# A change to a kernel

A Trainium2 kernel in raw Bass. Each change is traced through the code before it is run; then its result is given, and at the end why.

## The inputs

From the reference program:

~~~python
D_MODEL = 1024
BATCH = 1
SEQ = 1024
DEPTH = 1
DEC_BATCH = 8
DEC_SEQ = 4
PAST_LEN = 1024
PAGE_SIZE = 128
HEAD_DIM = 64
NSA_HEADS = 8
NSA_GROUPS = 2
NSA_HPG = NSA_HEADS // NSA_GROUPS
RET_HEADS = 4
RET_DK = 64
RET_DV = 64
MEM_HEADS = 4
N_MEM = 256
CMP_BLK = 32
CMP_STRIDE = 16
CMP_HID = 256
SLC_BLK = 64
N_SEL = 16
WINDOW = 512
Q_BLK = 128
RET_CHUNK = 128
N_EXPERTS = 32
TOP_K = 4
D_FF = 1024
SWIGLU_LIMIT = 7.0
SWIGLU_ALPHA = 1.702
MOE_BLK = 128
EPS = 1e-6
NEG = -1e30
BIG = 1e9
ROPE_BASE = 10000.0
SLC_RATIO = SLC_BLK // CMP_STRIDE
CMP_OVL = CMP_BLK // CMP_STRIDE - 1
NSA_Q_COLS = NSA_HEADS * HEAD_DIM
NSA_KV_COLS = 2 * NSA_GROUPS * HEAD_DIM
NSA_GATE_COLS = 3 * NSA_HEADS
RET_QK_COLS = RET_HEADS * RET_DK
RET_V_COLS = RET_HEADS * RET_DV
MEM_Q_COLS = MEM_HEADS * HEAD_DIM
SPLIT_SIZES = (NSA_Q_COLS, NSA_KV_COLS, NSA_KV_COLS, NSA_KV_COLS, NSA_GATE_COLS,
               RET_QK_COLS, RET_QK_COLS, RET_V_COLS, RET_V_COLS, MEM_Q_COLS)
~~~

The reference program's inputs, by name, type and shape:

~~~text
x_prompt: float32 [1, 1024, 1024]
x_sample: float32 [8, 4, 1024]
mem_prompt: float32 [1, 256, 1024]
cache_cmp_kv: float32 [1, 80, 128, 2, 2, 64]
cache_slc_kv: float32 [1, 80, 128, 2, 2, 64]
cache_win_kv: float32 [1, 8, 512, 2, 2, 64]
state_ret: float32 [1, 8, 4, 64, 64]
cache_mem_kv: float32 [1, 8, 256, 2, 4, 64]
page_table: int32 [8, 8]
norm1_g: float32 [1, 1024]
w_in: float32 [1, 1024, 2584]
q_norm_g: float32 [1, 64]
k_norm_cmp_g: float32 [1, 64]
k_norm_slc_g: float32 [1, 64]
k_norm_win_g: float32 [1, 64]
cmp_pe_k: float32 [1, 32, 64]
cmp_w1_k: float32 [1, 2048, 256]
cmp_w2_k: float32 [1, 256, 64]
cmp_pe_v: float32 [1, 32, 64]
cmp_w1_v: float32 [1, 2048, 256]
cmp_w2_v: float32 [1, 256, 64]
ret_norm_g: float32 [1, 64]
mem_norm_g: float32 [1, 1024]
w_mem_kv: float32 [1, 1024, 512]
mem_q_norm_g: float32 [1, 64]
mem_k_norm_g: float32 [1, 64]
w_out: float32 [1, 1024, 1024]
norm2_g: float32 [1, 1024]
w_router: float32 [1, 1024, 32]
b_router: float32 [1, 32]
w_up: float32 [1, 32, 1024, 2048]
b_up: float32 [1, 32, 2048]
w_down: float32 [1, 32, 1024, 1024]
b_down: float32 [1, 32, 1024]
~~~

## The kernel

This version passes the check below. Parts that the changes do not touch are left out, as marked.

~~~python
import concourse.bass as bass
from concourse import mybir
from contextlib import ExitStack
ALU = mybir.AluOpType
ACT = mybir.ActivationFunctionType
AX = mybir.AxisListType
F32 = mybir.dt.float32
BF16 = mybir.dt.bfloat16
I32 = mybir.dt.int32
P = 128
D = 1024
KC = D // P
S = 1024
PT = S // P
DB, QS = 8, 4
SR = DB * QS
T = S + SR
NT = PT + 1
HD = 64
G, HPG = 2, 4
# ... lines 21 to 23 left out
CQ, CKC, CKS, CKW, CGT, CRQ, CRK, CRV, CRG, CMQ = 0, 512, 768, 1024, 1280, 1304, 1560, 1816, 2072, 2328
EPS = 1e-6
NEG = -1e30
NCMP = 63
# ... lines 28 to 31 left out
NE, TOPK, FF = 32, 4, 1024
ALPHA, LIMIT = 1.702, 7.0
CAP = 176
WIDTHS = tuple(max(min(CAP, 180 - 4 * r), 168 - 2 * r, P) for r in range(NE))
NWIDE = sum(w > P for w in WIDTHS)
OB = 128
OB_MAX = -(-(T - P) // OB)
NOB = max(min((T * TOPK - n) // OB, n * OB_MAX) for n in range(1, NE + 1))
NG = -(-CAP // 32)
PAD = 32 * NG
TROWS = -(-(T + PAD) // 256) * 256
def shape_tables():
# ... lines 44 to 63 left out
    dn = p[None, None, :] - p[:, None, None]
# ... lines 65 to 75 left out
    for pair in range(2):
# ... lines 77 to 82 left out
    dn = a[None, :] - a[:, None]
    ds = np.zeros((P, 4, SR))
# ... lines 85 to 98 left out
    tok, gc = (p // 32) * QS + rq, (p % 32) // QS
# ... lines 100 to 108 left out
    at, packed = {}, []
# ... lines 110 to 119 left out
    tok = np.full((P, NT), T, np.int32)
# ... lines 121 to 128 left out
def rows(t):
    return SR if t == PT else P
def bc(ap, n):
    return ap.unsqueeze(2).broadcast_to([ap.shape[0], ap.shape[1], n])
def phase_project(nc, k):
    i, o, at, C = k.i, k.o, k.at, k.C
# ... lines 135 to 139 left out
    with ExitStack() as ctx:
        sb = lambda n, s, d=F32: ctx.enter_context(nc.sbuf_tensor(n, s, d))
        ps = lambda n, s, d=F32: ctx.enter_context(nc.psum_tensor(n, s, d))
        sem = k.sem
# ... lines 144 to 254 left out
        def _(pe):
            ident = C[:, at["ident"]]
# ... lines 257 to 421 left out
        def _(dve):
            n_dc = [0]
            def link(ins):
                n_dc[0] += 1
                ins.then_inc(s_dc, 1)
                dve.wait_ge(s_dc, n_dc[0])
# ... lines 428 to 440 left out
            def norm(t):
# ... lines 442 to 470 left out
                src = zz[:R, CRQ:CRQ + 512].rearrange("p (h x) -> p h x", x=32)
# ... lines 472 to 483 left out
            def retention(t):
# ... lines 485 to 488 left out
                for pair in range(2):
                    ins = nc.vector.scalar_tensor_tensor(out=Rst[:, pair, :], in0=Rst[:, pair, :],
# ... lines 491 to 508 left out
def phase_compress(nc, k):
    i, o, at, C, B = k.i, k.o, k.at, k.C, k.B
# ... lines 511 to 514 left out
    with ExitStack() as ctx:
        sb = lambda n, s, d=F32: ctx.enter_context(nc.sbuf_tensor(n, s, d))
        ps = lambda n, s, d=F32: ctx.enter_context(nc.psum_tensor(n, s, d))
        sem = k.sem
# ... lines 519 to 555 left out
        def load_pages(eng, gi, pool):
            b0, nb = SRC[gi]
            for b in range(nb):
                for pg in range(PAGES):
# ... lines 560 to 563 left out
                    src = i["cache_cmp_kv"][0, bass.ds(page, 1)].rearrange("o (m r) k g d -> (o m) r (k g) d", r=2)
                    h = 64 * (pg % 2)
                    dst = x2[h:h + 64, b, pg // 2].rearrange("p a (r d) -> p r a d", r=2)
# ... lines 567 to 621 left out
        def _(pe):
            ident = C[:, at["ident"]]
# ... lines 624 to 688 left out
            def link(ins):
                n_dc[0] += 1
                ins.then_inc(s_dc, 1)
                dve.wait_ge(s_dc, n_dc[0])
# ... lines 693 to 719 left out
def phase_prompt(nc, k):
    i, o, at, C, B = k.i, k.o, k.at, k.C, k.B
    wide = lambda x: UNITS[x][1] >= 4 and UNITS[x][0] in ("L", "W")
    win = lambda qt: list(range(max(0, qt - 4), qt + 1))
    UNITS = []
# ... lines 725 to 750 left out
    NPT, LAG = 4, 2
# ... lines 752 to 756 left out
    with ExitStack() as ctx:
        sb = lambda n, s, d=F32: ctx.enter_context(nc.sbuf_tensor(n, s, d))
        ps = lambda n, s, d=F32: ctx.enter_context(nc.psum_tensor(n, s, d))
        sem = k.sem
# ... lines 761 to 772 left out
        s_sc, s_nm, s_ex, s_p = sem("scores_done"), sem("neg_max_ready"), sem("exp_done"), sem("p_scaled")
        s_t, s_te = sem("p_transposed"), sem("pT_evicted")
        s_pv, s_o = sem("value_step_done"), sem("attn_out_copied")
        s_dc, s_out, s_z = sem("prompt_dve_chain"), sem("ret_state_stored"), sem("zero_ready")
# ... lines 777 to 782 left out
        def _(sp):
            sp.dma_start(o["ret_p"].rearrange("l b (i a) d e -> (l b a d) i e", a=2), k.Rst[:]).then_inc(s_out, 16)
            sp.dma_start(k.slot_dram.rearrange("e (r s) w -> (e r) (s w)", r=4), i["empty_slots"].rearrange("e (r s) w -> (e r) (s w)", r=4)).then_inc(s_out, 16)
            sp.wait_ge(s_z, 1)
            for rows_dram in (k.acc_dram, k.h_dram):
                sp.dma_start(rows_dram[T:T + PAD, :].rearrange("(b p) d -> p b d", p=PAD // 2),
                             zero[:PAD // 2].unsqueeze(1).broadcast_to([PAD // 2, 2, D])).then_inc(s_out, 16)
            sp.wait_ge(s_out, 64)
        @block.gpsimd
        def _(pool):
            nc.gpsimd.memset(zero[:], 0.0).then_inc(s_z, 1)
        @block.tensor
        def _(pe):
            ident = C[:, at["ident"]]
            def scores(x):
# ... lines 798 to 814 left out
                else:
                    kT, first = (k.ksT, 0) if kind == "L" else (k.kwT, win(qt)[0])
# ... lines 817 to 827 left out
                    else:
# ... lines 829 to 833 left out
                        for gg in range(G):
# ... lines 835 to 837 left out
                            if gg == 0:
                                mm.then_inc(s_sc, 1)
                mm.then_inc(s_sc, 1)
# ... lines 841 to 860 left out
            def values(y):
# ... lines 862 to 864 left out
                src = PTs[y % NPT]
# ... lines 866 to 899 left out
        def _(act):
            def exponentials(x):
# ... lines 902 to 909 left out
                if kind == "M":
                    if qt:
                        act.wait_ge(s_t, last_step[("M", qt - 1, 0)] + 1)
                    for h in range(4):
                        c0 = 512 * (h % 2) + 256 * (h // 2)
                        ins = nc.scalar.activation(Pm[:, h, :], t[:, c0:c0 + 256], ACT.Exp, bias=nm[:, r, h:h + 1],
                                                   accum_out=den[:, r, h:h + 1])
                    ins.then_inc(s_ex, 1)
# ... lines 918 to 922 left out
                for g in range(G):
                    if wide(x) and g:
                        act.wait_ge(s_nm, ex_by[x])
                    src = sc[g][:, 0:w] if wide(x) else t[:, 512 * g:512 * g + w]
                    ins = nc.scalar.activation(pbuf(qt, c)[:, g, b:b + w], src, ACT.Exp, bias=nm[:, r, g:g + 1],
                                               accum_out=den[:, r, g:g + 1])
                    if wide(x) or g:
                        ins.then_inc(s_ex, 1)
            def evict(y):
# ... lines 932 to 938 left out
                nc.scalar.copy(PTs[y % NPT][:w, 0:n], ptp[y % 2][:w, 0:n]).then_inc(s_te, 1)
            nc.scalar.activation(k.gate[:, 0:PT, :], k.gate[:, 0:PT, :], ACT.Sigmoid).then_inc(s_sg, 1)
            nc.scalar.activation(k.gate[:SR, PT, :], k.gate[:SR, PT, :], ACT.Sigmoid).then_inc(s_sg, 1)
# ... lines 942 to 949 left out
        def _(dve):
            n_dc = [0]
            def link(ins):
                n_dc[0] += 1
                ins.then_inc(s_dc, 1)
                dve.wait_ge(s_dc, n_dc[0])
            def maxima(x):
                kind, qt, c = UNITS[x]
                t, r = sc[x % 2], x % 4
                dve.wait_ge(s_sc, ex_by[x] - wide(x))
# ... lines 960 to 962 left out
                if kind == "C":
# ... lines 964 to 967 left out
                    ins = nc.vector.tensor_tensor(Pc[:], s3, bc(cst[:, 0, :], NCMP), ALU.add)
                elif kind == "M":
                    ins = red(nm[:, r, :].rearrange("p (i a) -> p a i", a=2), t[:].rearrange("p (a i n) -> p a i n", a=2, i=2))
                elif not wide(x):
                    ins = red(nm[:, r, 0:2], t[:].rearrange("p (g n) -> p g n", g=G)[:, :, 0:width(kind, qt)])
                else:
                    red(nm[:, r, 0:1], sc[0][:, 0:width(kind, qt)]).then_inc(s_nm, 1)
                    dve.wait_ge(s_sc, ex_by[x])
                    ins = red(nm[:, r, 1:2], sc[1][:, 0:width(kind, qt)])
                ins.then_inc(s_nm, 1)
            def scale(x):
# ... lines 979 to 981 left out
                if kind == "C":
# ... lines 983 to 989 left out
                    ins = nc.vector.tensor_tensor(Pc[:], Pc[:], bc(cst[:, 2, :], NCMP), ALU.mult)
                elif kind == "M":
                    link(nc.vector.reciprocal(rs[:, r, :], den[:, r, :]))
                    ins = nc.vector.tensor_tensor(Pm[:], Pm[:], bc(rs[:, r, :], 256), ALU.mult)
                else:
                    link(nc.vector.reciprocal(rs[:, r, 0:G], den[:, r, 0:G]))
                    w, b = width(kind, qt), base(kind)
                    for g in range(G):
                        p = pbuf(qt, c)[:, g, b:b + w]
                        gt = (g * HPG + c) * 3 + (1 if kind == "L" else 2)
                        ins = nc.vector.tensor_scalar(p, p, rs[:, r, g:g + 1], k.gate[:, qt, gt:gt + 1], ALU.mult, ALU.mult)
                ins.then_inc(s_p, 1)
# ... lines 1002 to 1011 left out
            nc.vector.tensor_copy(identb[:], C[:, at["ident"]])
# ... lines 1013 to 1017 left out
            nc.vector.tensor_copy(cmpb[:], B[:, at["cmpmask"]].rearrange("p (t n) -> p t n", t=PT)).then_inc(s_m, 1)
            dve.wait_ge(s_sg, 2)
            copied = 0
            for x in range(len(AT)):
                first = x < len(UNITS) and not wide(x)
# ... lines 1023 to 1035 left out
def load_caches(eng, k, st, pool):
    for b in range(DB // 2):
        bb = DB // 2 * st + b
        for pg in range(PAGES):
# ... lines 1040 to 1043 left out
            src = k.i["cache_slc_kv"][0, bass.ds(page, 1)].rearrange("o t k g d -> (o t) (k g d)")
            eng.dma_start(k.nat[:, b, pg, :], src).then_inc((k.s_cache, k.s_cache_pool)[pool][st], 16)
# ... lines 1046 to 1057 left out
def phase_sample(nc, k):
    i, o, at, C, B = k.i, k.o, k.at, k.C, k.B
    NB = DB // 2
    SL, NS, WN, NW, CM = 0, 1024, 1056, 1568, 1600
    with ExitStack() as ctx:
        sb = lambda n, s, d=F32: ctx.enter_context(nc.sbuf_tensor(n, s, d))
        ps = lambda n, s, d=F32: ctx.enter_context(nc.psum_tensor(n, s, d))
        sem = k.sem
# ... lines 1066 to 1082 left out
        s_z, s_q = sem("queries_zeroed"), sem("queries_spread")
# ... lines 1084 to 1106 left out
        def _(pe):
            ident = C[:, at["ident"]]
            def turn(st, r):
                for j in range(NTR[st]):
# ... lines 1111 to 1114 left out
                    for m in range(4):
                        if st == 2:
                            src = nat_m[r][:, m % 2, (m // 2) * P:(m // 2 + 1) * P]
                        else:
                            src = nat[:, r, 4 * j + m, 0:P] if j < 2 else natw[:, r, m, 0:P]
                        mm = nc.tensor.transpose(tp[n % 3][:, m, :], src, ident)
                    mm.then_inc(s_t, 1)
            def score(st, r):
# ... lines 1123 to 1126 left out
                first, last = r == 0, r == len(rows_of[st]) - 1
# ... lines 1128 to 1140 left out
            for st in range(3):
# ... lines 1142 to 1167 left out
                if st < 2:
# ... lines 1169 to 1176 left out
                    nc.tensor.transpose(tp[0][:NCMP, 2, :], Pr[:, CM:], ident).then_inc(s_pt, 1)
# ... lines 1178 to 1204 left out
        def evict_keys(eng, copy, st, r, e):
            for j in range(NTR[st]):
# ... lines 1207 to 1212 left out
                copy(kT[r % 2][:, 512 * j:512 * j + 512], tp[n % 3][:].rearrange("p a b -> p (a b)")).then_inc(s_te[e], 1)
# ... lines 1214 to 1231 left out
        def _(pool):
            nc.gpsimd.memset(Qz[:], 0.0)
            nc.gpsimd.memset(Qf[:], 0.0)
            nc.gpsimd.memset(k.qT[:, :, 512:1024], 0.0).then_inc(s_z, 1)
# ... lines 1236 to 1238 left out
        def _(dve):
            n_dc = [0]
            def link(ins):
                n_dc[0] += 1
                ins.then_inc(s_dc, 1)
                dve.wait_ge(s_dc, n_dc[0])
            nc.vector.memset(imp[:], 0.0)
            nc.vector.memset(pen[:], 0.0)
            dve.wait_ge(s_z, 1)
            for st in range(2):
                for g in range(G):
                    h = slice(64 * g, 64 * g + 64)
                    src = k.qT[h, :, S + 16 * st:S + 16 * st + 16].rearrange("p c (b q) -> p b c q", q=QS)
# ... lines 1252 to 1263 left out
            for st in range(3):
# ... lines 1265 to 1318 left out
                else:
# ... lines 1320 to 1326 left out
                    for a in range(2):
                        h = slice(64 * a, 64 * a + 64)
                        for m in range(2):
                            src = ob[h, m * P:m * P + P].rearrange("p (b h q) -> p b h q", h=4, q=QS)[:, :, 2 * m + a, :]
                            nc.vector.tensor_copy(k.mixT[h, 6 + m, S:T].rearrange("p (b q) -> p b q", q=QS), src)
def phase_retention_out(nc, k):
    i, o, at, C, B = k.i, k.o, k.at, k.C, k.B
    with ExitStack() as ctx:
        sb = lambda n, s, d=F32: ctx.enter_context(nc.sbuf_tensor(n, s, d))
        ps = lambda n, s, d=F32: ctx.enter_context(nc.psum_tensor(n, s, d))
        sem = k.sem
# ... lines 1338 to 1347 left out
        s_l, s_z, s_q, s_s, s_m, s_o, s_d = (sem("state_loaded"), sem("qxi_zeroed"), sem("qxi_spread"), sem("s_ret_scores"),
# ... lines 1349 to 1355 left out
        def _(sp):
            for m in range(2):
                sp.dma_start(st[:, m], dram_state(i["state_ret"])[:, m]).then_inc(s_l, 16)
            sp.dma_start(gain, i["ret_norm_g"].broadcast_to([P, HD])).then_inc(s_l, 16)
# ... lines 1360 to 1365 left out
        def _(pool):
            nc.gpsimd.memset(qx[:], 0.0).then_inc(s_z, 1)
            load_caches(pool, k, 0, True)
        @block.tensor
        def _(pe):
# ... lines 1371 to 1389 left out
            mm.then_inc(s_d, 1)
# ... lines 1391 to 1396 left out
                    mm = nc.tensor.transpose(tp[t % 2][:, m, :R], k.oret[:R, t, m * P:m * P + P], C[:R, at["ident"]][:, :R])
                mm.then_inc(s_t, 1)
        @block.scalar
        def _(act):
# ... lines 1401 to 1404 left out
            nc.scalar.activation(ms[:SR, 4 * PT:], ms[:SR, 4 * PT:], ACT.Sqrt).then_inc(s_rt, 1)
            for t in range(NT):
                act.wait_ge(s_t, t + 1)
                nc.scalar.copy(k.mixT[:, 4:6, t * P:t * P + rows(t)], tp[t % 2][:, 0:2, :rows(t)]).then_inc(s_e, 1)
        @block.vector
        def _(dve):
            n_dc = [0]
            def link(ins):
                n_dc[0] += 1
                ins.then_inc(s_dc, 1)
                dve.wait_ge(s_dc, n_dc[0])
            dve.wait_ge(s_z, 1)
            for r in range(DB):
                nc.vector.tensor_copy(qx[:, :, r, r * QS:(r + 1) * QS], k.rT[:, 2:4, r * QS:(r + 1) * QS])
            for h in range(4):
                last = nc.vector.tensor_tensor(vz[:, h], k.rvs[:, h * 64:h * 64 + 64].unsqueeze(1).broadcast_to([SR, DB, HD]),
# ... lines 1421 to 1431 left out
            dve.wait_ge(s_d, 1)
            for m in range(2):
                f = st[:, m].rearrange("p b e -> p (b e)")
                last = nc.vector.scalar_tensor_tensor(out=f, in0=f, scalar=C[:, at["decay"]][:, 2 + m:3 + m], in1=dR[m][:],
# ... lines 1436 to 1448 left out
            for R, ts, a, b in parts:
# ... lines 1450 to 1452 left out
                last = nc.vector.tensor_tensor(k.oret[:R, ts], k.oret[:R, ts], sg[:R, ts], ALU.mult)
            last.then_inc(s_f, 1)
def phase_out(nc, k):
    i, at, C, B = k.i, k.at, k.C, k.B
    with ExitStack() as ctx:
        sb = lambda n, s, d=F32: ctx.enter_context(nc.sbuf_tensor(n, s, d))
        ps = lambda n, s, d=F32: ctx.enter_context(nc.psum_tensor(n, s, d))
        sem = k.sem
# ... lines 1461 to 1468 left out
        ss = sb("ss_e", [P, 4 * NT])
        e64, ebase, ones = sb("e64", [P, NE]), sb("expert_base", [P, NE]), sb("ones_r", [P, P])
        hot, t1 = sb("onehot", [P, 2, TOPK, NE]), sb("rt1", [P, NE])
# ... lines 1472 to 1480 stand in the diff
        op = [[ps(f"eo{j}{n}", [P, 512]) for n in range(2)] for j in range(2)]
        tp = [ps(f"etp{j}", [P, 4, P]) for j in range(2)]
        rp, rk = ps("erp", [P, NE]), ps("rankp", [P, NE])
# ... lines 1484 to 1488 left out
        s_m, s_rk, s_e, s_ge, s_d, s_sc = (sem("chosen_ready"), sem("ranks_done"), sem("gate_diff"), sem("gate_exp_done"),
# ... lines 1490 to 1494 left out
        xsrc = lambda t: i["x_prompt"][0, t * P:(t + 1) * P, :] if t < PT else i["x_sample"].rearrange("b s d -> (b s) d")
# ... lines 1496 to 1500 left out
        def _(sp):
            def load_x(t):
                if t >= 2:
                    sp.wait_ge(s_x2, t - 1)
                sp.dma_start(x[t % 2][:rows(t), :], xsrc(t)).then_inc(s_x[t % 2], 16)
            load_x(0)
            load_x(1)
            sp.dma_start(g2, i["norm2_g"].broadcast_to([P, D])).then_inc(s_g, 16)
            sp.dma_start(br, i["b_router"].broadcast_to([P, NE])).then_inc(s_g, 16)
# ... lines 1510 to 1513 left out
            for t in range(NT):
# ... lines 1515 to 1517 left out
                R = rows(t)
# ... lines 1519 to 1521 left out
            first = sp.value_load(k.order[0:1, 0:1], min_val=0, max_val=NE - 1)
            wu = i["w_up"][0].rearrange("e (k p) (h q n) -> e p k h q n", p=P, h=2, q=2)
            for g in range(2):
                sp.dma_start(k.early[:, g], wu[bass.ds(first, 1), :, :, g, 0, :].rearrange("o p k n -> (o p) k n")).then_inc(s_u, 16)
            sp.wait_ge(s_st[0], 32 * 5)
# ... lines 1527 to 1540 stand in the diff
                R = rows(t)
                pe.wait_ge(s_h, t + 1)
                for j in range(2):
                    if t >= 1:
# ... lines 1545 to 1547 left out
                    for m in range(4):
                        c = 4 * j + m
                        mm = nc.tensor.transpose(tp[j][:, m, :R], h[t % 2][:R, c * P:c * P + P], C[:R, at["ident"]][:, :R])
# ... lines 1551 to 1557 left out
            def ranks(t):
                R = rows(t)
                pe.wait_ge(s_m, t + 1)
                if t >= 1:
                    pe.wait_ge(s_d, t)
                nc.tensor.matmul(rk[:R, :], ones[:, :R], before_me[:, t, :], start=True, stop=False)
                nc.tensor.matmul(rk[:R, :], B[:, at["before"]][:, :R], M[:, t, :], start=False, stop=True).then_inc(s_rk, 1)
# ... lines 1565 to 1578 left out
                        mm = nc.tensor.transpose(tp[m // 4][:, m % 4, :], braw[:, m, :], C[:, at["ident"]])
# ... lines 1580 to 1595 left out
        def _(act):
            def evict(t):
                R = rows(t)
                for j in range(2):
# ... lines 1600 to 1602 left out
                    nc.scalar.copy(hT[:, 4 * j:4 * j + 4, :R], tp[j][:, :, :R]).then_inc(s_te, 1)
            def gates(t):
                R = rows(t)
                act.wait_ge(s_e, t + 1)
                nc.scalar.activation(gd[:R, t % 2, :], gd[:R, t % 2, :], ACT.Exp, accum_out=gs[:R, t % 2:t % 2 + 1]).then_inc(s_ge, 1)
# ... lines 1608 to 1624 left out
        def _(dve):
            V = nc.vector
            n_dc = [0]
            def link(ins):
                n_dc[0] += 1
                ins.then_inc(s_dc, 1)
                dve.wait_ge(s_dc, n_dc[0])
            def rows_out(t):
# ... lines 1633 to 1637 left out
                for n in range(2):
                    half = xx[:R].rearrange("p (b y c j) -> p y c b j", b=4, y=2, c=4)[:, n]
                    last = V.tensor_tensor(half, blocks(op[t % 2][n][:R, :]), blocks(x[t % 2][:R, n * 512:n * 512 + 512]), ALU.add)
# ... lines 1641 to 1650 left out
            def choose(t):
# ... lines 1652 to 1656 left out
                for j in range(TOPK):
# ... lines 1658 to 1663 left out
                V.tensor_scalar(gd[:R, t % 2, :], v, v[:, 0:1], None, ALU.subtract).then_inc(s_e, 1)
                link(V.tensor_reduce(M[:R, t, :], hot[:R, t % 2].rearrange("p j e -> p e j"), AX.X, ALU.add))
                V.tensor_tensor(before_me[:, t + 1, :], before_me[:, t, :], M[:, t, :], ALU.add).then_inc(s_m, 1)
            def destinations(t):
                R = rows(t)
                dve.wait_ge(s_rk, t + 1)
# ... lines 1670 to 1685 stand in the diff
            for t in range(NT):
                rows_out(t)
                if t == 0:
                    dve.wait_ge(s_bt, 1)
                    V.tensor_copy(k.buT[:], tp[0][:].rearrange("p a b -> p (a b)"))
                    V.tensor_copy(k.bdT[:], tp[1][:, 0:2, :].rearrange("p a b -> p (a b)")).then_inc(s_bc, 1)
                    dve.wait_ge(s_bc, 1)
                    lin = k.buT[:].rearrange("p (e c) -> p e c", e=NE)[:, :, 8:16]
                    V.tensor_scalar(lin, lin, 1.0, None, ALU.add)
                if t >= 1:
# ... lines 1696 to 1703 stand in the diff
            V.scalar_tensor_tensor(out=k.key[:], in0=op[1][0][:, 0:NE], scalar=float(NE), in1=ex, op0=ALU.mult, op1=ALU.subtract)
            link(V.scalar_tensor_tensor(out=mine[:, 0:1], in0=op[1][0][:NE, NE:NE + 1], scalar=float(NE), in1=C[:NE, at["part"]],
                                        op0=ALU.mult, op1=ALU.subtract))
# ... lines 1707 to 1711 left out
def phase_experts(nc, k):
    i, at, C = k.i, k.at, k.C
    with ExitStack() as ctx:
        sb = lambda n, s, d=F32: ctx.enter_context(nc.sbuf_tensor(n, s, d))
        ps = lambda n, s, d=F32: ctx.enter_context(nc.psum_tensor(n, s, d))
        sem = k.sem
# ... lines 1718 to 1731 stand in the diff
        obf, osf = sb("obf", [P, NOB]), sb("osf", [P, NOB])
        obe, obs = sb("overflow_experts", [P, NOB + 1], I32), sb("overflow_starts", [P, NOB], I32)
        up = [ps(f"up{j}", [P, 2, 256]) for j in range(2)]
# ... lines 1735 to 1743 stand in the diff
                                               sem("y_rows_scaled"), sem("rows_added"))
        s_carry, s_dc = sem("wait_carrier"), sem("experts_dve_chain")
        s_l, s_nat, s_st = [sem(f"summed_loaded{t}") for t in range(NT)], [sem(f"rows_in_order_{n}") for n in ("dve", "act")], sem("outputs_stored")
        block = ctx.enter_context(nc.Block())
        h_quarters = k.h_dram.rearrange("r (b x) -> (r b) x", b=4)
        acc_quarters = k.acc_dram.rearrange("r (b x) -> (r b) x", b=4)
        slots = k.slot_dram.rearrange("e r w -> (e r) w")
        tiles = [t[:].rearrange("p a b n -> p (a b n)")[:, D * j:D * j + D] for t in (U[0], U[1], Dn) for j in range(8)]
        summed, natural = tiles[0:NT], tiles[NT:2 * NT]
        ORDER = [PT] + list(range(PT))
        stored = lambda ap: ap.rearrange("p (b c j) -> p c b j", b=4, c=KC)
# ... lines 1755 to 1762 stand in the diff
            eng.wait_ge(semaphore, value)
            if absorb and not isinstance(value, int):
                eng.sem_inc(s_carry, 1)
        def overflow(eng, body):
            eng.wait_ge(s_ov, 1)
            nblk = eng.value_load(obe[0:1, NOB:NOB + 1], min_val=0, max_val=NOB)
            with eng.If(nblk > 0):
                with eng.Fori(0, NOB) as b:
                    with eng.If(b < nblk):
                        body(b)
        def ordered_expert(eng, n):
            return eng.value_load(k.order[0:1, n:n + 1], min_val=0, max_val=NE - 1)
        def overflow_expert(eng, b):
            return eng.value_load(obe[0:1, bass.ds(b, 1)], min_val=0, max_val=NE - 1)
        @block.sync
        def _(sp):
            wu = i["w_up"][0].rearrange("e (k p) (h q n) -> e p k h q n", p=P, h=2, q=2)
            wd = i["w_down"][0].rearrange("e (q k p) n -> e p q k n", p=P, q=2)
            def load(n, e):
                pick = lambda ap: ap[bass.ds(e, 1)].rearrange("o p k n -> (o p) k n")
                for q in range(2):
# ... lines 1784 to 1789 stand in the diff
                    need(sp, s_dn, 8 * n)
                    sp.dma_start(Dn[:, q], pick(wd[:, :, q, :, :])).then_inc(s_wd[q], 16)
            for n in range(NE):
# ... lines 1793 to 1801 stand in the diff
            for t in ORDER:
                sp.dma_start(summed[t][:rows(t)], k.acc_dram[t * P:t * P + rows(t), :]).then_inc(s_l[t], 16)
            sp.wait_ge(s_st, 16 * NT)
        @block.gpsimd
        def _(pool):
            at_rows = lambda ap: bass.IndirectOffsetOnAxis(ap=ap, axis=0)
# ... lines 1808 to 1836 stand in the diff
        @block.tensor
        def _(pe):
            def expert(n, N):
                need(pe, s_hT, groups(n + 1))
                for c in range(8):
                    if c == 0 and isinstance(n, int) and n == 0:
                        pe.wait_ge(k.s_u0, 32)
                    elif c % 4 == 0:
                        need(pe, s_u[c // 4], 32 * n + (32 if c else 0))
                    need(pe, s_ln, n * 8 + max(c - 1, 0))
                    for h in range(2):
                        w0 = (c % 4) * P
                        for kk in range(KC):
                            mm = nc.tensor.matmul(up[c % 2][:, h, :N], U[c // 4][:, h, kk, w0:w0 + P], hT[:, kk, :N],
                                                  start=(kk == 0), stop=(kk == KC - 1))
                    mm.then_inc(s_up, 1)
                for d in range(8):
                    if d == 0:
                        need(pe, s_wd[0], n * 16 + 16)
                        need(pe, s_wd[1], n * 16 + 16)
                    need(pe, s_yT, n * 8 + max(d - 1, 0))
                    for kk in range(KC):
                        if d == 0:
                            need(pe, s_a, n * 8 + kk + 1)
# ... lines 1861 to 1866 stand in the diff
        @block.scalar
        def _(act):
            def scaled(n, gate, ng):
# ... lines 1870 to 1903 stand in the diff
                scaled(b + NE, lambda a: spread_o[:, 1, a:a + 1], 4)
            overflow(act, block_body)
            for m, t in enumerate(ORDER):
                R = rows(t)
                dst = k.o["xp"][0, t * P:t * P + P, :] if t < PT else k.o["xs"].rearrange("b s d -> (b s) d")
                if m % 2 == 1:
                    act.wait_ge(s_l[t], 16)
                    nc.scalar.copy(in_order(natural[t][:R]), stored(summed[t][:R])).then_inc(s_nat[1], 1)
                act.wait_ge(s_nat[m % 2], m // 2 + 1)
                act.dma_start(dst, natural[t][:R]).then_inc(s_st, 16)
        @block.vector
        def _(dve):
            V = nc.vector
            n_dc = [0]
            def link(ins):
                n_dc[0] += 1
# ... lines 1920 to 1935 stand in the diff
                    need(dve, s_up, n * 8 + c + 1)
                    V.tensor_scalar(gl[:, b, :N], up[b][:, 0, :N], bu[:, c:c + 1], LIMIT, ALU.add, ALU.min).then_inc(s_gl, 1)
                    V.tensor_scalar(ln[:, b, :N], up[b][:, 1, :N], bu[:, 8 + c:9 + c], 1.0 - LIMIT, ALU.add, ALU.max).then_inc(s_ln, 1)
                    need(dve, s_sg, n * 8 + c + 1)
                    V.tensor_tensor(gm[:, b, :N], gl[:, b, :N], sg[:, b, :N], ALU.mult).then_inc(s_gm, 1)
                    need(dve, s_gm, n * 8 + c + 1)
                    V.scalar_tensor_tensor(out=aT[:, c, :N], in0=ln[:, b, :N], scalar=1.0 + LIMIT, in1=gm[:, b, :N],
                                           op0=ALU.min, op1=ALU.mult).then_inc(s_a, 1)
                    if behind is not None and c == 1:
                        give_y(behind, groups_of[behind])
            def overflow_list():
# ... lines 1947 to 1968 left out
                link(V.tensor_tensor(ob[:], ex.unsqueeze(1).broadcast_to([P, NOB, NE]), bc(obf[:], NE), ALU.is_equal))
                link(V.tensor_tensor(ob[:], ob[:], st[:].unsqueeze(1).broadcast_to([P, NOB, NE]), ALU.mult))
                link(V.tensor_reduce(osf[:], ob[:], AX.X, ALU.add))
                link(V.scalar_tensor_tensor(out=osf[:], in0=C[:, at["blk"]], scalar=float(OB), in1=osf[:], op0=ALU.mult, op1=ALU.add))
                V.tensor_scalar(obs[:], osf[:], float(NE * TROWS - OB), None, ALU.min).then_inc(s_ov, 1)
            def columns_of(n_is, mine, rows_in, columns, everywhere, index):
                for w in range(2):
                    ins = V.transpose(columns[:, w, :], rows_in[:, :, w])
                ins.then_inc(s_is, 1)
                need(dve, s_is, n_is + 1, absorb=mine)
                for q in range(4):
                    ins = V.tensor_copy(everywhere[32 * q:32 * q + 32], columns[:])
# ... lines 1981 to 2013 stand in the diff
                if m % 2 == 0:
                    R = rows(t)
                    dve.wait_ge(s_l[t], 16)
                    V.tensor_copy(in_order(natural[t][:R]), stored(summed[t][:R])).then_inc(s_nat[0], 1)
def program(nc, i, o, at):
    k = Ctx()
    k.i, k.o = i, o
    with ExitStack() as ctx:
        taken = []
        def sem(name):
            taken.append(nc.alloc_semaphore(name))
            return taken[-1]
# ... lines 2026 to 2029 left out
        k.sem = sem
        k.at = {n: slice(a, a + w) for n, (a, w) in at.items()}
        dram = lambda n, s, d=F32: nc.dram_tensor(n, s, d, kind="Internal").ap()
        k.h_dram, k.acc_dram = dram("h_rows", (T + PAD, D)), dram("summed_rows", (T + PAD, D))
        k.slot_dram = dram("slot_tokens_gates", (NE, TROWS, 2))
        sb = lambda n, s, d=F32: ctx.enter_context(nc.sbuf_tensor(n, s, d))
        k.C = sb("tables_sb", [P, i["tables_a"].shape[1]])
        k.tok = sb("tokens_sb", [P, NT], I32)
        k.logits = sb("logits", [P, 6, NE])
        k.cnt, k.key, k.order = sb("expert_rows", [P, NE]), sb("size_key", [P, NE]), sb("expert_order", [P, NE], I32)
        k.buT, k.bdT = sb("b_up_T", [P, NE * 16]), sb("b_down_T", [P, NE * 8])
        k.early = sb("w_up0", [P, 2, KC, 512])
        with ExitStack() as att:
# ... lines 2043 to 2049 left out
            k.gate = sb("gate", [P, NT, 24])
# ... lines 2051 to 2066 left out
            with ExitStack() as dec:
                k.nat = dec.enter_context(nc.sbuf_tensor("cache_rows", [P, DB // 2, PAGES, 256], F32))
                k.natw = dec.enter_context(nc.sbuf_tensor("window_rows", [P, DB // 2, 4, 256], F32))
# ... lines 2070 to 2093 left out
    (tables_a, tables_b), at, tokens, slots = shape_tables()
# ... lines 2095 to 2107 left out
~~~

## The check

Each version is built for the chip and then run in the instruction-level simulator with its race detector on. The run must end, and the outputs must be finite and agree with the reference within bounds. A version can fail by a data race, a semaphore race, a deadlock, NaN or inf, wrong values, a read of memory that it has not written, or a refusal by the build. The simulator fills memory that was never written with NaN and refuses most reads of bytes that still belong to an earlier tile.

## Change 1, to the kernel above

~~~diff
--- before.py
+++ after.py
@@ -1472,9 +1472,9 @@
         M, before_me = sb("chosen", [P, NT, NE]), k.qT[:, 2, 0:(NT + 1) * NE].rearrange("p (t e) -> p t e", t=NT + 1)
         tv, ti = sb("topv", [P, 2, TOPK]), sb("topi", [P, 1])
         gd, gs = sb("gate_exp", [P, 2, TOPK]), sb("gate_sum", [P, 2])
-        pair = sb("token_gate", [P, NT, TOPK, 2])
+        pair = sb("token_gate", [P, PT, TOPK, 2])
         slot, hd, df = sb("slot", [P, NE]), sb("slot_hot", [P, TOPK, NE]), sb("destf", [P, TOPK])
-        dest = sb("dest", [P, NT, TOPK], I32)
+        dest, pair_s, dest_s = sb("dest", [P, PT, TOPK], I32), sb("token_gate_s", [P, 2]), sb("dest_s", [P, 1], I32)
         mine, bigger, hot32, number = sb("own_key", [NE, 2]), sb("bigger", [NE, NE]), sb("place_hot", [NE, NE]), sb("expert_number", [NE, P])
         free = k.natw[:].rearrange("p b m x -> p (b m x)")
         x = [free[:, D * j:D * j + D] for j in range(2)]
@@ -1527,14 +1527,16 @@
             sp.wait_ge(s_st[1], 32 * 4)
         @block.gpsimd
         def _(pool):
-            for t in range(NT):
-                R = rows(t)
+            table = k.slot_dram.rearrange("e r w -> (e r) w")
+            for t in range(PT):
                 pool.wait_ge(s_d, t + 1)
                 for j in range(TOPK):
-                    nc.gpsimd.indirect_dma_start(out=k.slot_dram.rearrange("e r w -> (e r) w"),
-                                                 out_offset=bass.IndirectOffsetOnAxis(ap=dest[:R, t, j:j + 1], axis=0),
-                                                 in_=pair[:R, t, j, :], in_offset=None).then_inc(s_sc, 16)
-            pool.wait_ge(s_sc, 16 * NT * TOPK)
+                    nc.gpsimd.indirect_dma_start(out=table, out_offset=bass.IndirectOffsetOnAxis(ap=dest[:, t, j:j + 1], axis=0),
+                                                 in_=pair[:, t, j, :], in_offset=None).then_inc(s_sc, 16)
+            pool.wait_ge(s_d, NT)
+            nc.gpsimd.indirect_dma_start(out=table, out_offset=bass.IndirectOffsetOnAxis(ap=dest_s[:], axis=0),
+                                         in_=pair_s[:], in_offset=None).then_inc(s_sc, 16)
+            pool.wait_ge(s_sc, 16 * (PT * TOPK + 1))
         @block.tensor
         def _(pe):
             def router(t):
@@ -1670,16 +1672,28 @@
                 link(V.tensor_tensor(slot[:R], rk[:R, :], ebase[:R], ALU.add))
                 link(V.tensor_tensor(hd[:R], hot[:R, t % 2], slot[:R].unsqueeze(1).broadcast_to([R, TOPK, NE]), ALU.mult))
                 link(V.tensor_reduce(df[:R], hd[:R], AX.X, ALU.add))
-                V.tensor_copy(dest[:R, t, :], df[:R])
+                if t < PT:
+                    V.tensor_copy(dest[:, t, :], df[:])
+                else:
+                    for j in range(TOPK):
+                        V.tensor_copy(dest_s[SR * j:SR * j + SR], df[:SR, j:j + 1])
                 dve.wait_ge(s_ge, t + 1)
                 link(V.reciprocal(gs[:R, t % 2:t % 2 + 1], gs[:R, t % 2:t % 2 + 1]))
-                V.tensor_scalar(pair[:R, t, :, 1], gd[:R, t % 2, :], gs[:R, t % 2:t % 2 + 1], None, ALU.mult).then_inc(s_d, 1)
+                if t < PT:
+                    ins = V.tensor_scalar(pair[:, t, :, 1], gd[:, t % 2, :], gs[:, t % 2:t % 2 + 1], None, ALU.mult)
+                else:
+                    for j in range(TOPK):
+                        ins = V.tensor_scalar(pair_s[SR * j:SR * j + SR, 1:2], gd[:SR, t % 2, j:j + 1], gs[:SR, t % 2:t % 2 + 1],
+                                              None, ALU.mult)
+                ins.then_inc(s_d, 1)
             ex = C[:, at["expert"]]
             V.memset(before_me, 0.0)
             V.memset(M[:], 0.0)
             V.memset(ones[:], 1.0)
             V.tensor_scalar(ebase[:], ex, float(TROWS), None, ALU.mult)
-            V.tensor_copy(pair[:, :, :, 0], bc(k.tok[:], TOPK))
+            V.tensor_copy(pair[:, :, :, 0], bc(k.tok[:, 0:PT], TOPK))
+            for j in range(TOPK):
+                V.tensor_copy(pair_s[SR * j:SR * j + SR, 0:1], k.tok[:SR, PT:NT])
             V.tensor_copy(number[:], C[:NE, at["part"]].broadcast_to([NE, P]))
             V.tensor_scalar(e64[:], ex, -64.0, None, ALU.add).then_inc(s_one, 1)
             dve.wait_ge(s_one, 1)
@@ -1696,8 +1710,8 @@
                     choose(t - 1)
                 if t >= 2:
                     destinations(t - 2)
+            destinations(NT - 2)
             choose(NT - 1)
-            destinations(NT - 2)
             destinations(NT - 1)
             dve.wait_ge(s_ct, 1)
             V.tensor_copy(k.cnt[:], op[1][0][:, 0:NE])
@@ -1718,14 +1732,13 @@
         U = [k.early, sb("w_up1", [P, 2, KC, 512])]
         Dn = sb("w_down", [P, 2, 4, D])
         got, turned = sb("slot_rows", [P, 2, 32, 2]), sb("slot_columns", [P, 2, 2, 32])
-        spread, idx = sb("slot_columns4", [P, 4, 2, 2, 32]), sb("row_index", [P, 4, 2, 32], I32)
-        got_f, turned_f = sb("slot_rows_f", [32, 32, 2]), sb("slot_columns_f", [32, 2, 32])
-        spread_f, idx_f = sb("slot_columns4_f", [P, 2, 32]), sb("row_index_f", [P, 32], I32)
+        rep, idx, gate = sb("quadrant_rows", [P, 4, P]), sb("row_index", [P, 8 * NE], I32), sb("gate_columns", [P, 8 * NE])
+        idx_n, gate_n, bu_n = sb("row_index_cur", [P, 4, 8], I32), sb("gates_cur", [P, 2, 8]), sb("b_up_cur", [P, 4, 16])
         got_o, turned_o = sb("slot_rows_o", [32, 32, 2]), sb("slot_columns_o", [32, 2, 32])
         spread_o, idx_o = sb("slot_columns4_o", [P, 2, 32]), sb("row_index_o", [P, 32], I32)
         xg, ysb = sb("x_rows", [P, NG, 256]), sb("y_rows", [P, NG, 256])
         hT, aT, yT = sb("hT", [P, KC, PAD]), sb("actT", [P, KC, CAP]), sb("yT", [P, KC, PAD])
-        bu, bd = sb("b_up_cur", [P, 16]), sb("b_down_cur", [P, 8])
+        bu_o, bd = sb("b_up_cur_o", [P, 16]), sb("b_down_cur", [P, 8])
         gl, ln, sg, gm = (sb("glu", [P, 2, CAP]), sb("lin", [P, 2, CAP]), sb("sig", [P, 2, CAP]), sb("glusig", [P, 2, CAP]))
         ones, nb, inc, st = sb("ones_e", [P, NE]), sb("nb", [P, NE]), sb("inc", [P, NE]), sb("start", [P, NE])
         over, cap, ob = sb("over", [P, NE]), sb("capacity", [P, NE]), sb("obt", [P, NOB, NE])
@@ -1735,9 +1748,10 @@
         dn = [ps(f"down{j}", [P, 512]) for j in range(2)]
         s_u = [sem(f"up_piece_loaded{q}") for q in range(2)]
         s_wd = [sem(f"down_piece_loaded{q}") for q in range(2)]
-        s_il, s_io, s_is, s_ix = [sem(f"slots_loaded{q}") for q in range(2)], sem("block_slots_loaded"), sem("slots_spread"), sem("row_index_ready")
+        s_il, s_io, s_is, s_ix = sem("slots_loaded"), sem("block_slots_loaded"), sem("slots_spread"), sem("row_index_ready")
+        s_tu, s_rp, s_gc, s_gn = sem("slots_turned"), sem("slots_replicated"), sem("gate_columns_ready"), sem("gates_cur_ready")
         s_z, s_ov = sem("buffers_zeroed"), sem("overflow_listed")
-        s_xg, s_hT = sem("rows_gathered"), sem("rowsT_ready")
+        s_xg, s_hT = [sem(f"rows_gathered{a}") for a in range(NG)], sem("rowsT_ready")
         s_bu, s_up, s_gl, s_ln, s_sg, s_gm, s_a = (sem("b_up_ready"), sem("up_done"), sem("glu_ready"), sem("lin_ready"),
                                                    sem("sigmoid_ready"), sem("glusig_ready"), sem("act_ready"))
         s_bd, s_dn, s_yT, s_yr, s_ys, s_acc = (sem("b_down_ready"), sem("down_done"), sem("yT_ready"), sem("y_rows_ready"),
@@ -1755,8 +1769,7 @@
         in_order = lambda ap: ap.rearrange("p (c b j) -> p c b j", b=4, c=KC)
         groups_of = [-(-n // 32) for n in WIDTHS]
         groups = lambda n: sum(groups_of[:n]) if isinstance(n, int) else 4 * n + (sum(groups_of) - 4 * NE)
-        at_place = lambda first, all_, *of: (lambda n: (lambda a: first[(slice(None), *of, slice(8 * n + a, 8 * n + a + 1))] if n < 2 else
-                                                        all_[(slice(None), n // 8, n // 4 % 2, *of, slice(8 * (n % 4) + a, 8 * (n % 4) + a + 1))]))
+        gathers = lambda a, n: sum(g > a for g in groups_of[:n]) if isinstance(n, int) else n + (sum(g > a for g in groups_of) - NE)
         def need(eng, semaphore, value, absorb=False):
             if isinstance(value, int) and value <= 0:
                 return
@@ -1784,6 +1797,9 @@
                     if isinstance(n, int) and n == 0 and q == 0:
                         continue
                     need(sp, s_up, 8 * n + 4 * q - 4)
+                    if isinstance(n, int) and n == 0:
+                        for a in range(groups_of[0]):
+                            sp.wait_ge(s_xg[a], 16)
                     for h in range(2):
                         sp.dma_start(U[q][:, h], pick(wu[:, :, :, h, q, :])).then_inc(s_u[q], 16)
                 for q in range(2):
@@ -1793,9 +1809,10 @@
                 load(n, ordered_expert(sp, n))
             def body(b):
                 start = sp.value_load(obs[0:1, bass.ds(b, 1)], min_val=0, max_val=NE * TROWS - OB)
-                need(sp, s_ix, b + 2, absorb=True)
+                need(sp, s_ix, b + NE, absorb=True)
                 sp.dma_start(got_o[0:4], slots[bass.ds(start, OB), :].rearrange("(a i) w -> a i w", i=32)).then_inc(s_io, 16)
                 load(b + NE, overflow_expert(sp, b))
+            sp.wait_ge(s_z, 1)
             overflow(sp, body)
             nblk = sp.value_load(obe[0:1, NOB:NOB + 1], min_val=0, max_val=NOB)
             need(sp, s_acc, nblk * 64 + 16 * groups(NE), absorb=True)
@@ -1808,29 +1825,27 @@
             def gather(n, index, ng):
                 need(pool, s_hT, groups(n), absorb=True)
                 for a in range(ng):
-                    nc.gpsimd.indirect_dma_start(out=xg[:, a, :], out_offset=None, in_=h_quarters, in_offset=at_rows(index(a))).then_inc(s_xg, 16)
+                    nc.gpsimd.indirect_dma_start(out=xg[:, a, :], out_offset=None, in_=h_quarters, in_offset=at_rows(index(a))).then_inc(s_xg[a], 16)
             def add_rows(n, index, ng):
                 need(pool, s_acc, groups(n) * 16, absorb=True)
                 for a in range(ng):
                     need(pool, s_ys, groups(n) + a + 1, absorb=True)
                     nc.gpsimd.indirect_dma_start(out=acc_quarters, out_offset=at_rows(index(a)), in_=ysb[:, a, :], in_offset=None,
                                                  compute_op=ALU.add).then_inc(s_acc, 16)
-            placed = at_place(idx_f, idx)
-            nc.gpsimd.memset(got_f[:], 0.0).then_inc(s_z, 1)
-            nc.gpsimd.memset(got[:], 0.0).then_inc(s_z, 1)
-            pool.wait_ge(s_ix, 1)
-            gather(0, placed(0), groups_of[0])
+            placed = lambda n: (lambda a: idx_n[:, n % 4, a:a + 1])
             nc.gpsimd.memset(yT[:], 0.0)
             nc.gpsimd.memset(got_o[:], 0.0).then_inc(s_z, 1)
-            gather(1, placed(1), groups_of[1])
-            pool.wait_ge(s_ix, 2)
+            for n in range(2):
+                pool.wait_ge(s_ix, n + 1)
+                gather(n, placed(n), groups_of[n])
             for n in range(NE):
                 add_rows(n, placed(n), groups_of[n])
                 if n + 2 < NE:
+                    pool.wait_ge(s_ix, n + 3)
                     gather(n + 2, placed(n + 2), groups_of[n + 2])
             def body(b):
                 index = lambda a: idx_o[:, a:a + 1]
-                need(pool, s_ix, b + 3, absorb=True)
+                need(pool, s_ix, b + NE + 1, absorb=True)
                 gather(b + NE, index, 4)
                 add_rows(b + NE, index, 4)
             overflow(pool, body)
@@ -1861,6 +1876,12 @@
                         mm = nc.tensor.matmul(dn[d % 2][:, :N], Dn[:, kk // 4, kk % 4, d * P:d * P + P], aT[:, kk, :N],
                                               start=(kk == 0), stop=(kk == KC - 1))
                     mm.then_inc(s_dn, 1)
+            pe.wait_ge(s_tu, 1)
+            for q in range(4):
+                mm = nc.tensor.matmul(dn[0][:].rearrange("p (w h q j) -> p q h w j", w=2, h=2, q=4)[:, q], rep[:, q, :], turned[:],
+                                      start=(q == 0), stop=(q == 3))
+            mm.then_inc(s_rp, 1)
+            pe.wait_ge(s_gc, 1)
             for n in range(NE):
                 expert(n, WIDTHS[n])
             overflow(pe, lambda b: expert(b + NE, OB))
@@ -1870,34 +1891,32 @@
                 for a in range(ng):
                     need(act, s_yr, groups(n) + a + 1)
                     nc.scalar.activation(ysb[:, a, :], ysb[:, a, :], ACT.Copy, scale=gate(a)).then_inc(s_ys, 1)
-            placed = at_place(spread_f, spread, 1)
+            placed = lambda n: (lambda a: gate_n[:, n % 2, a:a + 1])
             def body(n, N, e, behind=None):
                 need(act, s_yT, n * 8)
+                if isinstance(n, int):
+                    nc.scalar.copy(gate_n[:, n % 2], gate[:, bass.ds(e * 8, 8)]).then_inc(s_gn, 1)
                 nc.scalar.copy(bd[:], k.bdT[:, bass.ds(e * 8, 8)]).then_inc(s_bd, 1)
                 for c in range(8):
                     need(act, s_gl, n * 8 + c + 1)
                     nc.scalar.activation(sg[:, c % 2, :N], gl[:, c % 2, :N], ACT.Sigmoid, scale=ALPHA).then_inc(s_sg, 1)
                     if behind is not None and c == 2:
+                        act.wait_ge(s_gn, behind + 1)
                         scaled(behind, placed(behind), groups_of[behind])
                 need(act, s_bd, n + 1)
                 need(act, s_yr, groups(n), absorb=True)
                 for d in range(8):
                     need(act, s_dn, n * 8 + d + 1)
                     nc.scalar.activation(yT[:, d, :N], dn[d % 2][:, :N], ACT.Identity, bias=bd[:, d:d + 1]).then_inc(s_yT, 1)
-            def load_slots(n, dst, semaphore):
-                e = ordered_expert(act, n)
-                src = k.slot_dram[bass.ds(e, 1), 0:256, :].rearrange("o (a i) w -> (o a) i w", i=32)
-                act.dma_start(dst, src).then_inc(semaphore, 16)
+            for h in range(2):
+                act.dma_start(got[:, h], k.slot_dram[16 * h:16 * h + 16, 0:256, :].rearrange("e (a i) w -> e a (i w)", i=32)).then_inc(s_il, 16)
+            act.wait_ge(s_ix, 1)
+            nc.scalar.copy(gate[:], dn[0][:, 8 * NE:16 * NE]).then_inc(s_gc, 1)
+            act.wait_ge(s_gc, 1)
             act.wait_ge(s_z, 1)
-            for n in range(2):
-                load_slots(n, got_f[8 * n:8 * n + 8], s_il[0])
-            act.wait_ge(s_z, 2)
-            for n in range(2, NE):
-                p0 = 32 * (n // 8) + 8 * (n % 4)
-                load_slots(n, got[p0:p0 + 8, n // 4 % 2], s_il[1])
-            act.wait_ge(s_z, 3)
             for n in range(NE):
                 body(n, WIDTHS[n], ordered_expert(act, n), n - 1 if n else None)
+            act.wait_ge(s_gn, NE)
             scaled(NE - 1, placed(NE - 1), groups_of[NE - 1])
             def block_body(b):
                 body(b + NE, OB, overflow_expert(act, b))
@@ -1920,16 +1939,21 @@
                 ins.then_inc(s_dc, 1)
                 dve.wait_ge(s_dc, n_dc[0])
             def take_x(n, ng):
-                need(dve, s_xg, 16 * groups(n + 1), absorb=True)
                 for a in range(ng):
+                    need(dve, s_xg[a], 16 * gathers(a, n + 1), absorb=True)
                     V.transpose(hT[:, :, 32 * a:32 * a + 32], xg[:, a, :].rearrange("p (c j) -> p c j", c=KC)).then_inc(s_hT, 1)
             def give_y(n, ng):
                 need(dve, s_yT, n * 8 + 8, absorb=True)
                 need(dve, s_acc, groups(n) * 16, absorb=True)
                 for a in range(ng):
                     V.transpose(ysb[:, a, :].rearrange("p (c j) -> p c j", c=KC), yT[:, :, 32 * a:32 * a + 32]).then_inc(s_yr, 1)
-            def body(n, N, e, behind=None):
-                V.tensor_copy(bu[:], k.buT[:, bass.ds(e * 16, 16)]).then_inc(s_bu, 1)
+            def prepare(n):
+                e = ordered_expert(dve, n)
+                if n >= 4:
+                    dve.wait_ge(s_acc, 16 * groups(n - 3))
+                V.tensor_copy(idx_n[:, n % 4], idx[:, bass.ds(e * 8, 8)]).then_inc(s_ix, 1)
+                V.tensor_copy(bu_n[:, n % 4], k.buT[:, bass.ds(e * 16, 16)]).then_inc(s_bu, 1)
+            def body(n, N, bu, behind=None):
                 need(dve, s_bu, n + 1)
                 for c in range(8):
                     b = c % 2
@@ -1981,33 +2005,33 @@
                 ins.then_inc(s_is, 1)
                 need(dve, s_is, n_is + 2, absorb=mine)
                 V.tensor_scalar(index[:], everywhere[:, 0], 4.0, C[:, at["quarter"]], ALU.mult, ALU.add).then_inc(s_ix, 1)
-            dve.wait_ge(s_il[0], 32)
-            columns_of(0, False, got_f, turned_f, spread_f, idx_f)
-            take_x(0, groups_of[0])
-            body(0, WIDTHS[0], ordered_expert(dve, 0))
-            dve.wait_ge(s_il[1], 16 * (NE - 2))
+            for q in range(4):
+                V.tensor_copy(rep[:, q, :].rearrange("p (b j) -> p b j", b=4),
+                              C[:, at["ident"]][:, 32 * q:32 * q + 32].unsqueeze(1).broadcast_to([P, 4, 32]))
+            dve.wait_ge(s_il, 32)
             for h in range(2):
                 for w in range(2):
                     ins = V.transpose(turned[:, h, w, :], got[:, h, :, w])
-            link(ins)
-            for q in range(4):
-                for b in range(4):
-                    ins = V.tensor_copy(spread[32 * b:32 * b + 32, q], turned[32 * q:32 * q + 32])
-            link(ins)
-            for q in range(4):
-                ins = V.tensor_scalar(idx[:, q], spread[:, q, :, 0], 4.0, C[:, at["quarter"]], ALU.mult, ALU.add)
-            ins.then_inc(s_ix, 1)
+            ins.then_inc(s_tu, 1)
+            dve.wait_ge(s_rp, 1)
+            link(V.tensor_scalar(idx[:], dn[0][:, 0:8 * NE], 4.0, C[:, at["quarter"]], ALU.mult, ALU.add))
+            for n in range(2):
+                prepare(n)
             overflow_list()
-            for n in range(1, NE):
+            for n in range(NE):
                 take_x(n, groups_of[n])
-                body(n, WIDTHS[n], ordered_expert(dve, n), n - 1)
+                if n + 2 < NE:
+                    prepare(n + 2)
+                body(n, WIDTHS[n], bu_n[:, n % 4], n - 1 if n else None)
             give_y(NE - 1, groups_of[NE - 1])
             def block_body(b):
                 need(dve, s_io, 16 + b * 16, absorb=True)
                 need(dve, s_acc, groups(b + NE) * 16, absorb=True)
-                columns_of(2 * b + 2, True, got_o, turned_o, spread_o, idx_o)
+                columns_of(2 * b, True, got_o, turned_o, spread_o, idx_o)
                 take_x(b + NE, 4)
-                body(b + NE, OB, overflow_expert(dve, b))
+                e = overflow_expert(dve, b)
+                V.tensor_copy(bu_o[:], k.buT[:, bass.ds(e * 16, 16)]).then_inc(s_bu, 1)
+                body(b + NE, OB, bu_o)
                 give_y(b + NE, 4)
             overflow(dve, block_body)
             for m, t in enumerate(ORDER):
~~~

### Trace

**1. Hunks in order.**
- phase_out tables: `pair` and `dest` shrink from NT=9 to PT=8 tiles. `pair_s` [128,2] and `dest_s` [128,1] are new.
- phase_out Pool: 8×4 scatters plus one 128-row scatter. The final wait is 16·33 on `s_sc`.
- phase_out DVE: writes for t=PT go to `dest_s`/`pair_s`. `destinations(NT-2)` moves ahead of `choose(NT - 1)`.
- phase_experts buffers: the `_f` set and `spread` go. `rep`, `gate`, `idx_n`, `gate_n`, `bu_n` and `bu_o` come.
- Semaphores: `s_il` becomes one, `s_xg` becomes NG=6, and `s_tu, s_rp, s_gc, s_gn` are new. `gathers` replaces `at_place`.
- SP: waits on `s_xg[a]` before the first U[1] load, `s_ix` base NE, and a `s_z` wait.
- Pool: per-expert `s_ix` waits, with indices from `idx_n`.
- PE: four matmuls into `dn[0]`.
- ACT: two slot loads, a gate copy from PSUM, and `gate_n` per expert.
- DVE: `rep`, `turned`, `idx`, `prepare`, and a loop from n=0.

**2. Sample scatter: are all 128 rows written?** `dest_s[SR * j:SR * j + SR]` for j=0..3 covers partitions 0-31, 32-63, 64-95 and 96-127. `pair_s` column 0 comes from `k.tok[:SR, PT:NT]` and column 1 from `gd[:SR, t % 2, j:j + 1]`, both over the same partitions. Each instruction has a single tensor input at partition 0, and the `tensor_scalar` writes have a scalar in the same quadrant. Outputs start at multiples of 32. The increment of `s_d` sits on the last write, after the `dest_s` copies on the same queue. PT tiles give 8 and t=8 gives 9, which is NT. Pool waits for NT. The (token, expert) pairs are distinct, so no destination row repeats. 8·4+1 = 33 increments of 16 match the final wait. `link(V.tensor_reduce(df...))` and the linked reciprocal order the reads.

**3. Does moving `destinations(NT-2)` block?** The last loop trip (t=8) runs choose(7) and destinations(6). Destinations(7) then needs `s_rk` ≥ 8 and `s_ge` ≥ 8. Ranks(7) needs `s_m` ≥ 8 (choose 0..7 done) and `s_d` ≥ 7 (destinations 0..6 done). Gates(7) needs `s_e` ≥ 8, also done. The PE and ACT loop orders are left out; by the printed waits, nothing in tile 7 needs choose(8). `hot[:, t % 2]` has parities 1 and 0, and choose(8) overwrites parity 0, whose destinations(6) is past.

**4. Slot loads.** `got[:, h]` receives 16 experts × 8 × 64 values = 8192 = 128·64. Partition is 8·(e%16)+a, h=e//16. The source is written [16,8,64] against a [128,32,2] destination: equal counts and the same walk order. Whether the builder wants equal shapes is something the Trainium skill does not say, so it stays a residual doubt. All bytes of `got` are written, so the removed `got` memset leaves no hole. DVE waits `s_il` ≥ 32, the total of both loads.

**5. The matmul permutation.** The block transpose gives turned[32q+i,h,w,j] = got[32q+j,h,i,w], with 32q+j = 8(e%16)+a, so j = 8(e%4)+a. `rep[k,q,32b+i]` is 1 where k = 32q+i. The product on partition 32b+i is therefore turned[32q+i,h,w,j]. The output column is 256w+128h+32q+j = 256w+8e+a. So columns 0..255 are tokens and 256..511 gates, each at 8e+a, matching `idx[:, bass.ds(e * 8, 8)]` and `gate[:, bass.ds(e * 8, 8)]`. For e=31, the start 248 plus 8 ends at 256. Output and moving shapes are both [128,2,2,32], 512 fp32 in all, one bank.

**6. Does `start=(q == 0)` lose data?** The Trainium skill's PSUM page says `first_mm` clears the written bits of the whole bank on the quadrants written, and a later matmul without it overwrites where the bit is clear. Trips q=1,2,3 write columns disjoint from q=0 and from each other, find clear bits and overwrite. No column is touched twice.

**7. Who touches bank `dn[0]` and when?** PE writes and increments `s_rp`. DVE waits `s_rp` ≥ 1 and reads 0..255, and its link waits for completion. Then `prepare(0)` increments `s_ix`. ACT waits `s_ix` ≥ 1 and reads 256..511, so it never meets the DVE read. ACT increments `s_gc`, PE waits on it, and only then does expert 0 write `dn[0]`. The order holds throughout. `rep` is written on DVE ahead of the transposes that carry `s_tu`.

**8. Startup cycle?** Pool does its memsets, then waits `s_ix` 1. DVE needs `s_il` and `s_rp`; PE needs `s_tu`. SP holds U[1] until `s_xg[0..5]` ≥ 16, i.e. gather(0), which uses no weights. groups_of[0] = ceil(176/32) = 6, so all six are raised. ACT's `s_z` ≥ 1 follows both memsets on Pool, each core in its own order; `yT` is therefore zero before ACT writes it.

**9. `s_xg[a]` counts.** Widths give groups 6 for r=0..4, 5 for r=5..19, and 4 after. take_x(0) waits 16 on each a. At n=5 (ng=5), a=4 waits 96, raised by gathers 0..5. At n=31, a=3 waits 512. Block b waits 16(b+33). Could two gathers share a semaphore in flight? gather(n) needs `s_hT` ≥ groups(n), so take_x(n-1) has already waited for the previous one. Each threshold names one DMA.

**10. `idx_n` with four slots.** prepare(4) runs after take_x(2) and waits `s_acc` ≥ 16·groups(1) = 96: add_rows(0) has landed, and gather(0) landed before take_x(0). On Pool, add_rows(0) precedes gather(2), so take_x(2) already implies its issue and no cycle forms. Middle: prepare(18) waits groups(15), expert 14's adds, and 14%4 = 18%4. Last: prepare(31) at n=29 waits groups(28), slot 27%4 = 3. add_rows(n) waits for all earlier adds before issuing, so a later DMA cannot fill the count. Pool waits `s_ix` n+3 before gather(n+2).

**11. Gates and biases.** ACT writes `gate_n[:, n % 2]` at body(n). scaled(n-1) reads the other slot after `s_gn` ≥ n, and body(n+1) overwrites that slot after its own wait `s_yT` ≥ 8(n+1), met by Identity activations issued after scaled(n-1). The tail waits NE. `bu_n` is written two experts ahead and waited with `s_bu` n+1; slot reuse at n+4 follows body(n) on DVE, whose `s_gm` waits cover its reads of the slot.

**12. Overflow counts.** `s_ix` is 32 before blocks. SP block b waits b+32 and Pool b+33, after columns_of raises it. `s_is` now starts at 0, and `columns_of(2 * b, ...)` waits 2b+1 and 2b+2. `s_bu` reaches 32+b+1, the value body needs. SP waits for the `got_o` memset through `s_z`.

**13. Space and names.** Added 2048+1024+1024+128+64+256+64 = 4608 bytes against 4032 removed (2048+1024+256+256+256+128+64), so small growth. No printed line still uses `at_place`, `spread` or `got_f`. The hidden lines of `overflow_list` now run before expert 0; what they read is not shown.

**14. Weighing.** No step ended in a fault. The riskiest new access is the shared use of `dn[0]`, closed by `act.wait_ge(s_ix, 1)` and `pe.wait_ge(s_gc, 1)`. What doubt remains is the load's unequal shapes, the unseen loop orders and the hidden lines of `overflow_list`. The forecast is that the version passes.

Verdict before the run: it passes the check (chance of passing: 79 in 100).

### Result

The version passed the check. It also gave the right result on a Trainium2 chip.

## Why change 1 passed

A near version failed with a data race:

~~~text
RaceCondition: Single-core race (core 0)
WRITE(yT) without proper synchronization with prior op WRITE(yT) which is Pool instruction #154, but this WRITE is only synchronized with Pool instructions through #153.
Prior Instruction I-12943 :  PL Memset out=[dt.float32@yT_set:[[1536, 128], [1, 1536]]] mode=Const constant=0 
Current Instruction I-21589 : ACT Activation wait:S[down_done]>=1 out=[dt.float32@yT_set:[[1536, 128], [1, 176]]] in=[dt.float32@down0_set:[[512, 128], [1, 176]], dt.float32@b_down_cur_set:[[8, 128], [1, 1]], 1, 0] func=ActivationFunctionType.Identity  update:S[yT_ready]++1
~~~

From that version to this one:

~~~diff
--- before.py
+++ after.py
@@ -1914,4 +1914,5 @@
             nc.scalar.copy(gate[:], dn[0][:, 8 * NE:16 * NE]).then_inc(s_gc, 1)
             act.wait_ge(s_gc, 1)
+            act.wait_ge(s_z, 1)
             for n in range(NE):
                 body(n, WIDTHS[n], ordered_expert(act, n), n - 1 if n else None)
~~~

The easiest place to break is `yT`. Pool zeroes all of it with `nc.gpsimd.memset(yT[:], 0.0)`, and ACT then writes `yT[:, d, :N]`. The change replaces the old ACT startup, whose `act.wait_ge(s_z, 3)` covered this memset, with a new one, so the order must be stated again.

The near version differs only by lacking `act.wait_ge(s_z, 1)` before ACT's expert loop. Its message names the pair: the `yT` Memset, Pool #154, and the Identity activation waiting on `down_done`, synchronized with Pool only through #153. The activation does depend on Pool's gathers, through `s_xg[a]`, `s_hT`, `s_up`, `s_a` and `s_dn`. That chain starts at DMAs issued after the memset and never at its completion. The message's rule decides: such a chain does not order the two writes.

The added wait is met only by `nc.gpsimd.memset(got_o[:], 0.0).then_inc(s_z, 1)`, which follows the `yT` memset on Pool. The Trainium skill's GPSIMD page says an instruction completes when all eight cores have signalled, idle ones included, and that a core takes its next instruction after finishing its share of the last. The increment therefore comes after the `yT` zeroes.

The new traffic in bank `dn[0]` is kept apart by `s_rp`, `s_ix` and `s_gc`.

The trace in hindsight. The forecast was right. Step 8 decided it: it took `s_z` ≥ 1 on ACT as following both memsets, "`yT` is therefore zero before ACT writes it", which is the line whose absence made the near version fail. Step 14 ranked `dn[0]` as the riskiest access instead; step 7 closes that one soundly.



Step 3 rested on the left-out PE and ACT loop orders, step 4 on whether the builder takes [16,8,64] against [128,32,2], and step 13 on the hidden lines of `overflow_list`. The pass settles the build question of step 4 and shows that the other two did no harm in the run made.

To carry over. When an engine's startup is rewritten, check that each wait it held on a Pool memset's semaphore is restated before the first write to the cleared buffer; a chain through DMAs that Pool issued after the memset, with no wait for its completion and no drain between, does not order that write.
